# Gate and retention-gate projection pairs: Winograd product order, PSUM accumulation across products, and the surrounding head schedule

A Trainium2 kernel in Tile, reviewed for correctness before it was run.

## The reference

~~~python
import math
import jax
import jax.numpy as jnp
from jax import lax
import numpy as np
D_MODEL = 1024
BATCH = 1
SEQ = 512
DEPTH = 1
DEC_BATCH = 1
DEC_SEQ = 256
PAST_LEN = 128
N_META = 16
NORM_EPS = 1e-6
SSM_WIDTH = D_MODEL // 2
SSM_GROUP = 16
SSM_GROUPS = SSM_WIDTH // SSM_GROUP
SSM_STATE = 64
SSM_DT_MIN = 1e-3
SSM_DT_MAX = 1e-1
RET_HEADS = 4
RET_QK_DIM = 128
RET_V_DIM = 2 * RET_QK_DIM
RET_QK_WIDTH = RET_HEADS * RET_QK_DIM
RET_V_WIDTH = RET_HEADS * RET_V_DIM
RET_CHUNK = 128
ROPE_BASE = 10000.0
D_FF = ((-(-8 * D_MODEL // 3) + 255) // 256) * 256
IN_SPLITS = (SSM_WIDTH, RET_QK_WIDTH, RET_QK_WIDTH, RET_V_WIDTH, RET_V_WIDTH, D_MODEL, D_MODEL)
IN_WIDTH = sum(IN_SPLITS)
IN_SPLIT_POINTS = tuple(sum(IN_SPLITS[:i + 1]) for i in range(len(IN_SPLITS) - 1))
kernel_name = "hybrid_s5_retention_encoder"
def _rmsnorm(x, g):
    xf = x.astype(jnp.float32)
    return xf * lax.rsqrt(jnp.mean(xf * xf, axis=-1, keepdims=True) + NORM_EPS) * g.astype(jnp.float32)
def _rope(x, pos):
    half = x.shape[-1] // 2
    inv = ROPE_BASE ** (-jnp.arange(half, dtype=jnp.float32) / half)
    ang = pos[:, None] * inv[None, :]
    cos = jnp.cos(ang)[None, :, None, :]
    sin = jnp.sin(ang)[None, :, None, :]
    x1, x2 = x[..., :half], x[..., half:]
    return jnp.concatenate([x1 * cos - x2 * sin, x1 * sin + x2 * cos], axis=-1)
def _cplx_scan_combine(e1, e2):
    a1r, a1i, b1r, b1i = e1
    a2r, a2i, b2r, b2i = e2
    return (a1r * a2r - a1i * a2i,
            a1r * a2i + a1i * a2r,
            a2r * b1r - a2i * b1i + b2r,
            a2r * b1i + a2i * b1r + b2i)
def _s5_branch(u, lam_re, lam_im, log_step, b_re, b_im, c_re, c_im, d_skip):
    f32 = jnp.float32
    bsz, seq_len, _ = u.shape
    ug = u.astype(f32).reshape(bsz, seq_len, SSM_GROUPS, SSM_GROUP)
    y = ug * d_skip.astype(f32).reshape(SSM_GROUPS, SSM_GROUP)
    a_shape = (1, seq_len, SSM_GROUPS, SSM_STATE)
    for direction in range(2):
        lr = lam_re[direction].astype(f32)
        li = lam_im[direction].astype(f32)
        dt = jnp.exp(log_step[direction].astype(f32))[:, None]
        mag = jnp.exp(lr * dt)
        ab_re = mag * jnp.cos(li * dt)
        ab_im = mag * jnp.sin(li * dt)
        den = lr * lr + li * li
        nr = ab_re - 1.0
        coef_re = (nr * lr + ab_im * li) / den
        coef_im = (ab_im * lr - nr * li) / den
        br = b_re[direction].astype(f32)
        bi = b_im[direction].astype(f32)
        bb_re = coef_re[..., None] * br - coef_im[..., None] * bi
        bb_im = coef_re[..., None] * bi + coef_im[..., None] * br
        bu_re = jnp.einsum('blgh,gph->blgp', ug, bb_re)
        bu_im = jnp.einsum('blgh,gph->blgp', ug, bb_im)
        a_re = jnp.broadcast_to(ab_re, a_shape)
        a_im = jnp.broadcast_to(ab_im, a_shape)
        _, _, s_re, s_im = lax.associative_scan(
            _cplx_scan_combine, (a_re, a_im, bu_re, bu_im), reverse=(direction == 1), axis=1)
        y = (y + jnp.einsum('blgp,ghp->blgh', s_re, c_re[direction].astype(f32))
             - jnp.einsum('blgp,ghp->blgh', s_im, c_im[direction].astype(f32)))
    return y.reshape(bsz, seq_len, SSM_WIDTH)
def _decay_matrix(log_gf, log_gb, n):
    i = jnp.arange(n)[:, None]
    j = jnp.arange(n)[None, :]
    df = jnp.maximum(i - j, 0).astype(jnp.float32)
    db = jnp.maximum(j - i, 0).astype(jnp.float32)
    return jnp.where(i >= j,
                     jnp.exp(log_gf[:, None, None] * df),
                     jnp.exp(log_gb[:, None, None] * db))
def _retention(q, k, v, log_gf, log_gb):
    bsz, seq_len = q.shape[:2]
    C = RET_CHUNK
    n_chunks = (seq_len - N_META) // C
    qm, km, vm = q[:, :N_META], k[:, :N_META], v[:, :N_META]
    def chunked(t):
        return t[:, N_META:].reshape(bsz, n_chunks, C, RET_HEADS, t.shape[-1])
    qr, kr, vr = chunked(q), chunked(k), chunked(v)
    s_real = jnp.einsum('bnchd,bnshd->bnhcs', qr, kr) * _decay_matrix(log_gf, log_gb, C)
    o_real = jnp.einsum('bnhcs,bnshe->bnche', s_real, vr)
    s_meta = jnp.einsum('bchd,bshd->bhcs', qm, km) * _decay_matrix(log_gf, log_gb, N_META)
    o_meta = jnp.einsum('bhcs,bshe->bche', s_meta, vm)
    pos_c = jnp.arange(C, dtype=jnp.float32)[:, None]
    pos_m = jnp.arange(N_META, dtype=jnp.float32)[:, None]
    xs = (jnp.moveaxis(qr, 1, 0), jnp.moveaxis(kr, 1, 0), jnp.moveaxis(vr, 1, 0))
    wq_f = jnp.exp(log_gf * (pos_c + 1.0))
    wk_f = jnp.exp(log_gf * (C - 1.0 - pos_c))
    carry_f = jnp.exp(log_gf * C)[None, :, None, None]
    state0 = jnp.einsum('bshd,bshe,sh->bhde', km, vm, jnp.exp(log_gf * (N_META - 1.0 - pos_m)))
    def fwd_step(state, chunk):
        qn, kn, vn = chunk
        out = jnp.einsum('bchd,bhde,ch->bche', qn, state, wq_f)
        state = carry_f * state + jnp.einsum('bshd,bshe,sh->bhde', kn, vn, wk_f)
        return state, out
    _, o_fwd = lax.scan(fwd_step, state0, xs)
    wq_b = jnp.exp(log_gb * (C - pos_c))
    wk_b = jnp.exp(log_gb * pos_c)
    carry_b = jnp.exp(log_gb * C)[None, :, None, None]
    def bwd_step(state, chunk):
        qn, kn, vn = chunk
        out = jnp.einsum('bchd,bhde,ch->bche', qn, state, wq_b)
        state = jnp.einsum('bshd,bshe,sh->bhde', kn, vn, wk_b) + carry_b * state
        return state, out
    state_meta, o_bwd = lax.scan(bwd_step, jnp.zeros_like(state0), xs, reverse=True)
    o_meta = o_meta + jnp.einsum('bchd,bhde,ch->bche', qm, state_meta,
                                 jnp.exp(log_gb * (N_META - pos_m)))
    o_real = o_real + jnp.moveaxis(o_fwd + o_bwd, 0, 1)
    return jnp.concatenate(
        [o_meta, o_real.reshape(bsz, n_chunks * C, RET_HEADS, RET_V_DIM)], axis=1)
def _encoder(x, meta_tokens, norm_mix_g, w_in, ssm_lam_re, ssm_lam_im, ssm_log_step,
             ssm_b_re, ssm_b_im, ssm_c_re, ssm_c_im, ssm_d, w_ssm_glu, ret_decay_logit,
             w_ret_out, w_out, norm_ffn_g, w_ffn_in, w_ffn_out, norm_final_g):
    f32 = jnp.float32
    bsz, seq, _ = x.shape
    seq_len = N_META + seq
    h = jnp.concatenate(
        [jnp.broadcast_to(meta_tokens.astype(f32)[None], (bsz, N_META, D_MODEL)), x.astype(f32)], axis=1)
    pos = jnp.arange(seq_len, dtype=f32)
    for layer in range(DEPTH):
        n1 = _rmsnorm(h, norm_mix_g[layer])
        proj = n1 @ w_in[layer].astype(f32)
        u, q, k, v, g_ret, gate_a, gate_b = jnp.split(proj, IN_SPLIT_POINTS, axis=-1)
        y_ssm = jax.nn.gelu(_s5_branch(u, ssm_lam_re[layer], ssm_lam_im[layer], ssm_log_step[layer],
                                       ssm_b_re[layer], ssm_b_im[layer], ssm_c_re[layer],
                                       ssm_c_im[layer], ssm_d[layer]))
        a_val, a_gate = jnp.split(y_ssm @ w_ssm_glu[layer].astype(f32), 2, axis=-1)
        branch_a = a_val * jax.nn.sigmoid(a_gate)
        q = _rope(q.reshape(bsz, seq_len, RET_HEADS, RET_QK_DIM), pos) * (RET_QK_DIM ** -0.5)
        k = _rope(k.reshape(bsz, seq_len, RET_HEADS, RET_QK_DIM), pos)
        v = v.reshape(bsz, seq_len, RET_HEADS, RET_V_DIM)
        log_g = jax.nn.log_sigmoid(ret_decay_logit[layer].astype(f32))
        o = _retention(q, k, v, log_g[0], log_g[1])
        o = o * lax.rsqrt(jnp.mean(o * o, axis=-1, keepdims=True) + NORM_EPS)
        o = o.reshape(bsz, seq_len, RET_V_WIDTH) * jax.nn.silu(g_ret)
        branch_b = o @ w_ret_out[layer].astype(f32)
        mixed = jax.nn.sigmoid(gate_a) * branch_a + jax.nn.sigmoid(gate_b) * branch_b
        h = h + mixed @ w_out[layer].astype(f32)
        n2 = _rmsnorm(h, norm_ffn_g[layer])
        ff_gate, ff_up = jnp.split(n2 @ w_ffn_in[layer].astype(f32), 2, axis=-1)
        h = h + (jax.nn.silu(ff_gate) * ff_up) @ w_ffn_out[layer].astype(f32)
    out = _rmsnorm(h, norm_final_g)
    return out[:, N_META:].astype(x.dtype)
def setup_inputs(seed: int = 0) -> dict:
    key = jax.random.key(seed)
    ks = jax.random.split(key, 24)
    f32 = jnp.float32
    def normal(k, shape):
        return jax.random.normal(k, shape, f32)
    def dense(k, fan_in, fan_out):
        return normal(k, (DEPTH, fan_in, fan_out)) * fan_in ** -0.5
    def gain(k, shape):
        return 1.0 + 0.02 * normal(k, shape)
    ssm_shape = (DEPTH, 2, SSM_GROUPS, SSM_STATE)
    b_shape = (DEPTH, 2, SSM_GROUPS, SSM_STATE, SSM_GROUP)
    c_shape = (DEPTH, 2, SSM_GROUPS, SSM_GROUP, SSM_STATE)
    n_idx = jnp.arange(SSM_STATE, dtype=f32)
    heads = jnp.arange(RET_HEADS, dtype=f32)
    decay_init = jnp.log(2.0 ** (5.0 + heads) - 1.0)
    return {
        "x_prompt": normal(ks[0], (BATCH, SEQ, D_MODEL)),
        "x_sample": normal(ks[1], (DEC_BATCH, DEC_SEQ, D_MODEL)),
        "meta_tokens": 0.5 * normal(ks[2], (N_META, D_MODEL)),
        "norm_mix_g": gain(ks[3], (DEPTH, D_MODEL)),
        "w_in": dense(ks[4], D_MODEL, IN_WIDTH),
        "ssm_lam_re": -0.5 + 0.01 * normal(ks[5], ssm_shape),
        "ssm_lam_im": jnp.pi * n_idx + 0.01 * normal(ks[6], ssm_shape),
        "ssm_log_step": jax.random.uniform(ks[7], (DEPTH, 2, SSM_GROUPS), f32,
                                           math.log(SSM_DT_MIN), math.log(SSM_DT_MAX)),
        "ssm_b_re": normal(ks[8], b_shape) * (2 * SSM_GROUP) ** -0.5,
        "ssm_b_im": normal(ks[9], b_shape) * (2 * SSM_GROUP) ** -0.5,
        "ssm_c_re": 0.5 * normal(ks[10], c_shape),
        "ssm_c_im": 0.5 * normal(ks[11], c_shape),
        "ssm_d": normal(ks[12], (DEPTH, SSM_WIDTH)),
        "w_ssm_glu": dense(ks[13], SSM_WIDTH, 2 * D_MODEL),
        "ret_decay_logit": decay_init + 0.01 * normal(ks[14], (DEPTH, 2, RET_HEADS)),
        "w_ret_out": dense(ks[15], RET_V_WIDTH, D_MODEL),
        "w_out": dense(ks[16], D_MODEL, D_MODEL),
        "norm_ffn_g": gain(ks[17], (DEPTH, D_MODEL)),
        "w_ffn_in": dense(ks[18], D_MODEL, 2 * D_FF),
        "w_ffn_out": dense(ks[19], D_FF, D_MODEL),
        "norm_final_g": gain(ks[20], (D_MODEL,)),
    }
def reference(x_prompt, x_sample, meta_tokens, norm_mix_g, w_in, ssm_lam_re, ssm_lam_im,
              ssm_log_step, ssm_b_re, ssm_b_im, ssm_c_re, ssm_c_im, ssm_d, w_ssm_glu,
              ret_decay_logit, w_ret_out, w_out, norm_ffn_g, w_ffn_in, w_ffn_out, norm_final_g):
    params = (meta_tokens, norm_mix_g, w_in, ssm_lam_re, ssm_lam_im, ssm_log_step,
              ssm_b_re, ssm_b_im, ssm_c_re, ssm_c_im, ssm_d, w_ssm_glu, ret_decay_logit,
              w_ret_out, w_out, norm_ffn_g, w_ffn_in, w_ffn_out, norm_final_g)
    y_prompt = _encoder(x_prompt, *params)
    y_sample = _encoder(x_sample, *params)
    return (y_prompt, y_sample)
_drawn_inputs = setup_inputs
def setup_inputs(seed=0):
    import zlib
    import numpy as np
    out = dict(_drawn_inputs(seed))
    spreads = {}
    factors = {'norm_mix_g': 3.965, 'ssm_lam_re': 8.0, 'norm_ffn_g': 4.087, 'norm_final_g': 2.958}
    for name, (base, spread) in spreads.items():
        noise = np.random.default_rng([zlib.crc32(name.encode()), seed]).standard_normal(out[name].shape)
        drawn = base * np.exp(spread * noise) if base else spread * noise
        out[name] = jnp.asarray(drawn.astype(out[name].dtype))
    for name, factor in factors.items():
        out[name] = (out[name] * factor).astype(out[name].dtype)
    return out
~~~

## The kernel before

This version passed the check below.

Parts that the change does not touch are left out, as marked.

~~~python
import math
from collections import deque
import concourse.bass as bass
import concourse.tile as tile
from concourse import mybir
from concourse.masks import make_identity
F32 = mybir.dt.float32
F32R = mybir.dt.float32r
I32 = mybir.dt.int32
AF = mybir.ActivationFunctionType
ALU = mybir.AluOpType
PSUM = bass.MemoryType.PSUM
DRAM = bass.MemoryType.DRAM
D = 1024
NM = 16
SP = 512
SS = 256
NT = SP + SS
NA = NT + NM
KT = D // 128
H = 4
DV = 256
G = 32
DFF = 2816
KF = DFF // 128
EPS = 1e-6
MAGIC = 12582912.0
QSCALE = 128 ** -0.5
SPILL = 10
WR = 3
WH = 6
EARLY = (1, 2)
AH = 6
WARM = 24
NPLAIN = 20
NC = 3
PV = ((1, 0, 1, 1), (0, 0, 0, 0), (0, 0, 1, 0), (0, 1, 1, 1))
ZR = (0, 1, 0, 1)
PL = {3: (1, 1, 0, 0), 5: (1, 1, 0, 0), 6: (0, 0, 0, 0)}
PLAN = (2, 0, 3, 0, 1, 1)
GE = ((1, 1, 0, 1), (1, 1, 1, 1), (1, 1, 1, 1), (1, 0, 1, 1))
CE = ((1, 0), (1, 1), (1, 0), (1, 1))
RS = ((1, 1, 1, 0), (1, 1, 1, 1), (1, 1, 0, 1), (1, 1, 1, 1))
DE = ((1, 1, 1, 1), (1, 1, 0, 1), (1, 1, 1, 1), (1, 1, 0, 1))
VLP = (0, 1, 2)
SEQ = 'B Z0 A D KS VM F V0 KL QD F C F F V1 F V2 KT S2 F F KU ST QL KR F F O2 S1 VL F Z2 F QU S0 O1 QR F DL Z1 QS F O0 F ZL'
HALF = 3.84
E_T = (0, 0.794)
R_T = (13, 0.997)
D_T = (15, 0.629)
X_T = (45, 1.361)
S_T = (12, 5.4)
T_FREE = 82.607
C_DT = 2.446
Y_T = (73, 3.91)
N0 = 11
def build(nc, tc, I, O):
    V = nc.vector
    A = nc.scalar
    P = nc.gpsimd
    T = nc.tensor
    def pool(name, bufs=1, side=None, space=None):
        kw = {}
        if space is not None:
            kw["space"] = space
        if side is not None:
            kw["side"] = side
        if space is not DRAM:
            kw["reuse_waits"] = "tile"
        return tc.tile_pool(name=name, bufs=bufs, **kw)
    def raw(t):
# ... lines 72 to 85 left out
    def stt(out, a, s, b, op0, op1):
        V.scalar_tensor_tensor(out=out, in0=a, scalar=s, in1=b, op0=op0, op1=op1)
    def act(out, a, f, **kw):
        A.activation(out=out, in_=a, func=f, **kw)
    C3, C4 = P, P
    MUL, ADD, SUB = ALU.mult, ALU.add, ALU.subtract
# ... lines 92 to 100 left out
    uscr = dr.tile([512, 8, 99], F32, name="uscr")
    yscr = dr.tile([512, 8, 97], F32, name="yscr")
    kdscr = dr.tile([G, 16, 15, 16], F32, name="kdscr")
    fbscr = dr.tile([G // 4, 128, 2, 4, 128], F32, name="fbscr")
    kqscr = dr.tile([2 * H, 128, NA], F32, name="kqscr")
    vscr = dr.tile([H, 128, 6, DV], F32, name="vscr")
    vmscr = dr.tile([H, 2 * NM, DV], F32, name="vmscr")
    zscr = dr.tile([H, 128, 6, DV], F32, name="zscr")
    tabscr = dr.tile([H, 128, 6, 256], F32, name="tabscr")
    gascr = dr.tile([KT, 128, NT], F32, name="gascr")
    gbscr = dr.tile([KT, 128, NT], F32, name="gbscr")
    pp_cm = pool("pp", bufs=2, space=PSUM)
    pp = enter(pp_cm)
    p1_cm = pool("p1", bufs=4, space=PSUM)
    p1 = enter(p1_cm)
    def pair():
        return pp.tile([128, 2, 512], F32, name="pair", tag="pair")
    def single():
        return p1.tile([128, 512], F32, name="single", tag="single")
    cp = enter(pool("cp"))
    ident = cp.tile([128, 128], F32, name="ident")
    make_identity(nc, ident)
    mhalf = cp.tile([128, 8], F32, name="mhalf")
    P.memset(mhalf, -0.5)
    zero8 = cp.tile([128, 8], F32, name="zero8")
# ... lines 126 to 129 left out
    def load(src, p=None):
        if p is None:
            r = wk.tile([128, 1024], F32, name="wraw", tag="wraw", bufs=WR)
        else:
            r = p.tile([128, 1024], F32, name="wrax", tag="wrax")
        nc.sync.dma_start(out=r, in_=src)
        return r
    def convert(x, eng=V, p=wk, bufs=WH, tag="w"):
        hi = p.tile([128, 512], F32R, name="whi", tag=tag + "hi", bufs=bufs)
        lo = p.tile([128, 512], F32R, name="wlo", tag=tag + "lo", bufs=bufs)
        act(hi, x, AF.Copy)
        tt(eng, lo, x, raw(hi), SUB)
        return hi, lo
    def whole(src, **kw):
        box = []
        def first():
# ... lines 146 to 148 left out
    class Ops:
# ... lines 150 to 162 left out
        def two(self):
            return [self.next(), self.next()]
    srcs = [I["win"][i] for i in range(44)] + [I["wro"][i] for i in range(KT)] + [I["wglu"][i] for i in range(KT)]
    raws = {}
    gp = hp = ha = pb = None
    def fetch(*js):
        for j in js:
            if j < len(srcs) and j not in raws:
                raws[j] = load(srcs[j], w4 if j % 4 == 3 else None)
    def plain(j, eng=V):
        def first():
            fetch(j, j + 1, j + 2)
            return convert(raws[j][:, 0:512], eng)
        return [first, lambda: convert(raws[j][:, 512:1024], eng)]
    def weights():
        for i in range(NPLAIN):
# ... lines 179 to 181 left out
        rq = [ret_unit(44 + 2 * i) for i in range(4)]
        for op in ("p1", "p5", "p2", "p3", "p6", "p7", "p4"):
            yield from (rq[0][op], rq[1][op])
        for u in rq[2:]:
            yield from (u[op] for op in ("p1", "p2", "p5", "p3", "p6", "p7", "p4"))
        for j in range(52, len(srcs)):
            yield from plain(j)
    def ret_unit(j):
        es = [(V, P)[b] for b in RS[(j - 44) // 2]]
        def pieces():
            g, u = raws[j], raws[j + 1]
            return g[:, 0:512], g[:, 512:1024], u[:, 0:512], u[:, 512:1024]
        def p1():
            fetch(j, j + 1)
            a11, a12, a21, a22 = pieces()
            w = convert(a11)
            tt(es[0], a21, a21, a22, ADD)
            tt(es[1], a11, a21, a11, SUB)
            return w
        def p2():
            a11, a12, a21, a22 = pieces()
            w = convert(a12)
            tt(es[2], a12, a12, a11, SUB)
            return w
        def p6():
            a11, a12, a21, a22 = pieces()
            w = convert(a11)
            tt(es[3], a11, a22, a11, SUB)
            return w
        def p7():
            w = convert(pieces()[0])
            if j != 46:
                fetch(j + 4)
            return w
        def p4():
            w = convert(pieces()[3])
            fetch(j + 5, *((j + 6,) if j == 44 else ()))
            return w
        return {"p1": p1, "p2": p2, "p6": p6, "p7": p7, "p4": p4,
                "p3": lambda: convert(pieces()[1]), "p5": lambda: convert(pieces()[2])}
    def pair_unit(i):
        j = NPLAIN + 2 * i
        def pieces():
            g, u = raws[j], raws[j + 1]
            return g[:, 0:512], g[:, 512:1024], u[:, 0:512], u[:, 512:1024]
        def early():
            a11, a12, a21, a22 = pieces()
            tt(P, a21, a21, a22, ADD)
        early_sums[i] = early
        def p1():
            fetch(j, j + 1, j + 2)
            a11, a12, a21, a22 = pieces()
            w = convert(a11)
            if i == 0:
                early()
            tt(P, a11, a21, a11, SUB)
            return w
        def p2():
            return convert(pieces()[1])
        def p6():
            a11, a12, a21, a22 = pieces()
            w = convert(a11)
            tt(P, a12, a12, a11, SUB)
            return w
        def p3():
            a11, a12, a21, a22 = pieces()
            w = convert(a12)
            tt(P, a11, a22, a11, SUB)
            return w
        def p7():
            w = convert(pieces()[0])
            fetch(j + 4)
            return w
        def p4():
            w = convert(pieces()[3])
            if i < 11:
                if i + 1 not in early_sums:
                    units[i + 1] = pair_unit(i + 1)
                early_sums[i + 1]()
            return w
        def p5():
            w = convert(pieces()[2])
            fetch(j + 5)
            return w
        return [p1, p2, p6, p3, p7, p4, p5]
    early_sums, units = {}, {}
    def wsl(w, off, n):
        return [x[:, off % 512:off % 512 + n] for x in w[off // 512]]
    def rstd_of(ss, width, p, n=1, parts=128):
        r = p.tile([128, n], F32, name="rstd", tag="rstd", bufs=4)
        v = p.tile([128, n], F32, name="rvar", tag="rvar", bufs=4)
        y = p.tile([128, n], F32, name="rtmp", tag="rtmp", bufs=4)
# ... lines 274 to 284 left out
    def rstd_from(part, ss, p, n=1):
        r, v, y = (p.tile([128, n], F32, name=m, tag=f"{m}{n}", bufs=3) for m in ("rstd", "rvar", "rtmp"))
# ... lines 287 to 305 left out
    n1 = [n1p.tile([128, KT, n], F32R, name=f"n1{s}") for s, n in (("hi", NA + NM), ("lo", NA))]
    sp_cm = pool("sp", side="right")
    sp = enter(sp_cm)
    lgc = cp.tile([128, 8], F32, name="lgc")
    dcols = cp.tile([128, 6, 4], F32, name="dcols")
    carry = cp.tile([128, 4], F32, name="carry")
    wm = cp.tile([16, 4], F32, name="wm")
    prm = sp.tile([128, 3, G], F32, name="prm")
    Bb = sp.tile([128, 2, G, 16], F32, name="Bb")
    Cc = sp.tile([128, 2, G, 16], F32, name="Cc")
    pwE = sp.tile([128, 2, 8, G], F32, name="pwE")
    pwF = sp.tile([128, 2, 9, G], F32, name="pwF")
    Dg = sp.tile([48, 16, G], F32, name="Dg")
    dcol = sp.tile([48, G], F32, name="dcol")
    eye = sp.tile([48, 16], F32, name="eye")
    nb = [0]
    tp = []
    def tmp(n=G, dt=F32):
        nb[0] += 1
        return tp[-1].tile([128, n], dt, name=f"pt{nb[0]}", tag="pt", bufs=44 if tp[-1] is x0 else 12)
# ... lines 326 to 359 left out
    pw = sp.tile([128, 2, 9, G], F32, name="pw")
    sc = A8 = None
    def s5_params():
# ... lines 363 to 427 left out
        def powers():
            for st, n in ((1, 1), (2, 2), (4, 4)):
                ts_ = [x0.tile([128, 4, G], F32, name="pq", tag="pq", bufs=4)[:, :n] for _ in range(4)]
# ... lines 431 to 440 left out
        bts = [x0.tile([128, G, 16], F32, name="bt", tag="bt", bufs=2) for _ in range(2)]
# ... lines 442 to 487 left out
    gmix = x0.tile([128, D], F32, name="gmix")
    braw = x0.tile([128, 2, G, 16], F32, name="braw")
    xts = [x0.tile([128, D], F32, name="xt", tag="xt", bufs=7) for _ in range(7)]
    nxs = [x0.tile([128, D], F32, name="nx", tag="nx", bufs=7) for _ in range(7)]
# ... lines 492 to 518 left out
    def row_scale(i):
        n = rows[i]
        ss = x0.tile([128, 1], F32, name="ss", tag="ss", bufs=4)
# ... lines 522 to 547 left out
    def v_block(p, j, w, kh):
        for k in range(4 * kh, 4 * kh + 4):
# ... lines 550 to 552 left out
            else:
                for i in range(2):
                    mm(p, n1[0][:, k, NT:], pair_w[i], k + i == 0, k + i == KT)
    def proj_block(ps, w, c0, width, kt=KT, act_src=n1, wofs=0, by_pass=False):
        if by_pass:
            for n, (i, j) in enumerate(((0, 0), (1, 0), (0, 1))):
# ... lines 559 to 565 left out
    def banks(ps):
        return [ps[:, 0], ps[:, 1]]
    def proj_fm(ps, w, meta=0, **kw):
        for b in range(2):
            proj_block(ps[:, b], w, 384 * b, 384 + meta * b, **kw)
# ... lines 571 to 575 left out
    def u_out(m):
        us = s5.tile([128, 8, 99], F32, name="us", tag="us", bufs=2)
# ... lines 578 to 640 left out
    Vt = s5.tile([128, G, 99], F32, name="Vt")
    X = s5.tile([128, 2, G, 99], F32, name="X")
    BK = 4
    NB = G // BK
    def gbank(b, pwt, t0, Bm, neg):
        gs = slice(b * BK, (b + 1) * BK)
        er9 = s5t.tile([128, BK, 9, 16], F32, name="er", tag="er", bufs=2)
        ei9 = s5t.tile([128, BK, 9, 16], F32, name="ei", tag="ei", bufs=2)
# ... lines 649 to 657 left out
        tm = s5.tile([128, BK, 8, 16], F32, name="tm", tag="tm", bufs=1)
        tn = s5t.tile([128, BK, 8, 16], F32, name="tn", tag="tn", bufs=1)
# ... lines 660 to 667 left out
    def e_lane():
        def transposed(e):
            et = s5.tile([128, 2, BK, 128], F32, name="et", tag="et", bufs=2)
# ... lines 671 to 730 left out
    def table_lane():
        bms = [s5t.tile([128, 2, BK, 48], F32, name=f"bm{i}") for i in range(2)]
# ... lines 733 to 735 left out
        for b in range(NB + 2):
# ... lines 737 to 754 left out
            if 0 < b < NB + 1:
# ... lines 756 to 758 left out
                ks = s5t.tile([48, BK, 9, 16], F32, name="ks", tag="ks", bufs=2)
# ... lines 760 to 770 left out
    GK = 2 * math.sqrt(2 / math.pi)
    def y_lane():
# ... lines 773 to 775 left out
        def load_t(b2):
            tables(2 * b2 + 1)
            tg = s5.tile([128, 2 * BK, 128], F32, name="tg", tag="tg", bufs=2)
# ... lines 779 to 782 left out
        def load_f(b):
            tables(b)
            fb = s5.tile([128, 2, BK, 128], F32, name="fb", tag="et", bufs=2)
            nc.sync.dma_start(out=fb, in_=fbscr[b])
            return fb
        def carried(b):
            gs = slice(b * BK, (b + 1) * BK)
            sy = s5.tile([128, 2, BK, 97], F32, name="sy", tag="us", bufs=2)
# ... lines 791 to 803 left out
        for b in range(NB + 1):
# ... lines 805 to 819 left out
            if b > 0:
                c = b - 1
                psv = pss.pop(c)
                if c % 2 == 0:
                    yss[c // 2] = s5.tile([128, 2 * BK, 97], F32, name="ys", tag="ys", bufs=2)
                ys = yss[c // 2]
                t1 = s5.tile([128, BK, 97], F32, name="gt1", tag="tm", bufs=1)
# ... lines 827 to 869 left out
    def ret_tables():
        def rt(tag):
            return s5.tile([128, 2, 256], F32, name="rt", tag=tag, bufs=2)
# ... lines 873 to 895 left out
    KH = [slice(0, 4), slice(4, 8)]
    TH = [slice(0, 384), slice(384, 768)]
# ... lines 898 to 904 left out
    def n1_split(op, c, x, eng=V):
        hi, lo = nops[op]
        act(hi[:, c], x, AF.Copy)
        tt(eng, lo[:, c], x, raw(hi[:, c]), SUB)
    def sums_lane():
        for c in range(4):
            x, y = (tc_.tile([128, 384], F32, name=n, tag=n) for n in ("sx", "sy"))
            rsum(y, T1, c, P)
            rsum(x, B22, c, P)
            tt(P, x, x, y, SUB)
            rsum(y, B11, c, P)
            yield
            n1_split(T3, c, x)
            tt(P, y, y, x, ADD)
            hi, lo = (raw(t[:, c]) for t in nops[B21])
            tt(P, x, hi, y, SUB)
            tt(P, x, x, lo, ADD)
            yield
            n1_split(T2, c, y)
            n1_split(T4, c, x)
            yield
    dlg = s5.tile([128, 8], F32, name="dlg")
    midx = s5.tile([16, 1], F32, name="midx")
    rel = s5.tile([128, 2, 256], F32, name="rel")
    jrow = s5.tile([128, 256], F32, name="jrow")
# ... lines 930 to 942 left out
    def run_event(name):
        nonlocal tn1, tc_
        if name == "free":
# ... lines 946 to 952 left out
            for op in (T4, T3, T2):
                nops[op] = [tn1.tile([128, 4, 384], F32R, name=f"n1t{op}{x}") for x in ("hi", "lo")]
# ... lines 955 to 961 left out
    def bank():
        banked[0] += 1
        return pb.tile([128, 512], F32, name="bank", tag="bank")
    def small(name, bufs=1):
        return gp.tile([128, 384], F32, name=name, tag=name, bufs=bufs)
    def mm3_onto(out, l, r):
        for a, b in ((0, 0), (0, 1), (1, 0)):
            T.matmul(out, l[a], r[b], start=False, stop=False, skip_group_check=True)
    def product(op, ops, kt=4, onto=None):
        w = ws.next()
        ps = bank()[:, :384] if onto is None else onto
        for k in range(kt):
            l, r = [x[:, k * 128:(k + 1) * 128] for x in w], [x[:, k, :] for x in ops[op]]
            if onto is None:
                mm3(ps, l, r, k == 0, k == kt - 1)
            else:
                mm3_onto(ps, l, r)
        return ps
    def gate_pair(i, done):
        def prod(op):
            return product(op, nops)
        q1, u1, u2 = small("q1"), small("u1"), small("u2")
        act(q1, prod(B11), AF.Copy)
        yield
        c11 = small("c", NC)
        tt(V, c11, prod(B21), q1, ADD)
        done(i, 0, 0, c11)
        yield
        tt(V, u1, prod(T2), q1, ADD)
        yield
        c12 = small("c", NC)
        tt(V, c12, prod(B22), u1, ADD)
        yield
        tt(V, u2, prod(T3), u1, ADD)
        yield
        c21 = small("c", NC)
        tt(V, c21, prod(T4), u2, ADD)
        done(i, 1, 0, c21)
        yield
        c22 = small("c", NC)
        p5 = prod(T1)
        tt(V, c12, p5, c12, ADD)
        done(i, 0, 1, c12)
        tt(V, c22, p5, u2, ADD)
        done(i, 1, 1, c22)
        yield
    def gate_done(i, r, c, x):
        act(x, x, AF.Sigmoid)
        nc.sync.dma_start(out=(gbscr if r else gascr)[i][:, TH[c]], in_=x)
    def gate_pairs():
        for i in range(KT):
            yield from gate_pair(i, gate_done)
    st = [dict() for _ in range(H)]
    def hilo(name, shape, src, eng=V, p=None):
        p = p or hp
        hi = p.tile(shape, F32R, name=name + "hi", tag=name + "hi")
        lo = p.tile(shape, F32R, name=name + "lo", tag=name + "lo")
# ... lines 1019 to 1021 left out
    def tab(h, name, j, bufs=1, p=None):
        t = (p or hp).tile([128, 2, 256], F32, name=name, tag=name, bufs=bufs)
        nc.sync.dma_start(out=t, in_=tabscr[h][:, 2 * j:2 * j + 2])
        return t
    def rotated(i, n):
        x = (hp if i % 2 else ha).tile([128, NA], F32, name="kr", tag="qr" if i % 2 else "kr", bufs=1 + i % 2)
        s = ha.tile([128, NA], F32, name="sw", tag="sw", bufs=1)
# ... lines 1029 to 1032 left out
    def turn(x, s):
        for a, z, c in ((0, SP, 0), (SP, NT, 0), (NT, x.shape[1], SP)):
            if z > a:
                tt(P, s[:, a:z], s[:, a:z], tabs[1][:, c:c + z - a], MUL)
                tt(V, x[:, a:z], x[:, a:z], tabs[0][:, c:c + z - a], MUL)
    def k_load(h):
        if h < H:
            st[h]["kr"], st[h]["ks"] = rotated(2 * h, NA)
            st[h]["kw"] = tab(h, "wk", 2, p=ha)
    def k_turn(h):
        if h < H:
            turn(st[h]["kr"], st[h]["ks"])
    def k_rope(h):
        if h < H:
            kr = st[h]["kr"]
            tt(V, kr, kr, st[h]["ks"], ADD)
            kwT = st[h]["kw"].rearrange("p a b -> p (a b)")
            tt(P, kwT, kr[:, 0:SP], kwT, MUL)
            st[h]["kwT"] = kwT
    def k_split(h):
        st[h]["k"] = hilo("kT", [128, NT], st[h]["kr"][:, :NT])
    def q_load(h):
        if h < H:
            st[h]["qr"], st[h]["qs"] = rotated(2 * h + 1, NT)
            st[h]["wq"] = tab(h, "wq", 1, 2)
    def dm_load(h):
# ... lines 1059 to 1066 left out
    def q_split(h):
        if h < H:
            st[h]["q"] = hilo("qT", [128, NT], st[h]["qr"])
    def q_decay(h):
        qr, wq = st[h]["qr"], st[h]["wq"]
        tt(P, wq[:, 1], qr[:, 0:256], wq[:, 1], MUL)
# ... lines 1073 to 1075 left out
    VP = (2, 0, 1)
    def vr():
        return ha.tile([128, 2, DV], F32, name="vr", tag="vr", bufs=2)
# ... lines 1079 to 1086 left out
    def vm_split(h):
        vmr = st[h]["vmr"]
        tt(P, vmr[:, 0], vmr[:, 0], vmr[:, 1], ADD)
        st[h]["vm"] = hilo("vm", [16, DV], vmr[:, 0], p=ha)
        v_load(h, 1)
    def v_split(h, i):
        if i == 0:
            st[h]["v"] = [hp.tile([128, 6, DV], F32R, name=n, tag=n) for n in ("vhi", "vlo")]
        j = 2 * VP[i]
        vhi, vlo = (x[:, j:j + 2] for x in st[h]["v"])
        act(vhi, st[h]["vr", i], AF.Copy)
        tt(P if i in VLP else V, vlo, st[h]["vr", i], raw(vhi), SUB)
        if i == 0:
            v_load(h, 2)
    def k_states(h):
        kr, kwT = st[h]["kr"], st[h]["kwT"]
        ps = bank()
        for j in range(4):
            T.transpose(ps[:, j * 128:(j + 1) * 128], kwT[:, j * 128:(j + 1) * 128], ident)
        kw = hilo("kw", [128, 512], ps, p=ha)
        ps = bank()
        T.transpose(ps[:16, :128], kr[:, NT:], ident)
        kmw = ha.tile([16, 128], F32, name="kmw", tag="kmw")
        ts(V, kmw, ps[:16, :128], wm[:, h:h + 1], MUL)
        st[h]["kw"] = kw
        st[h]["km"] = hilo("km", [16, 128], kmw, p=ha)
    def states(h):
        vhi, vlo = st[h]["v"]
        kw = st[h]["kw"]
        S0 = hp.tile([128, DV], F32, name="S0", tag="S0")
        S1 = hp.tile([128, DV], F32, name="S1", tag="S1")
        Sb = hp.tile([128, DV], F32, name="Sb", tag="Sb")
        pm = bank()
        mm3(pm[:, :256], st[h]["km"], st[h]["vm"], True, True)
        act(S0, pm[:, :256], AF.Copy)
        ps = bank()
        for j in range(2):
            mm3(ps[:, :256], [x[:, j * 128:(j + 1) * 128] for x in kw], [vhi[:, j], vlo[:, j]], j == 0, j == 1)
        for j in range(2, 4):
            mm3(ps[:, 256:], [x[:, j * 128:(j + 1) * 128] for x in kw], [vhi[:, j], vlo[:, j]], j == 2, j == 3)
        stt(S1, S0, carry[:, h:h + 1], ps[:, :256], MUL, ADD)
        act(Sb, ps[:, 256:], AF.Copy)
        st[h]["S"] = (S0, S1, Sb)
    def scores(h, ch):
        khl, qhl, dm = st[h]["k"], st[h]["q"], st[h]["dm"]
# ... lines 1132 to 1136 left out
        sr = hp.tile([128, 512], F32, name="sr", tag="sr", bufs=1)
        tt(V, sr, ps, dm.rearrange("p a b -> p (a b)"), MUL)
        st[h]["s", ch] = hilo("sT", [128, 512], sr)
    def outs(h, ch):
        vhi, vlo = st[h]["v"]
        S0, S1, Sb = st[h]["S"]
        qf, qb = st[h]["qf"], st[h]["qb"]
        shl = st[h]["s", ch]
        po = bank()
        for ct in range(2):
# ... lines 1147 to 1151 left out
            if ch == 0:
                mm(o, qb[:, ql], Sb, False, False)
            mm(o, qf[:, ch, ql], (S1 if ch == 1 else S0), False, True)
        ss = hp.tile([128, 2], F32, name="ssr", tag="ssr", bufs=3)
        zo = hp.tile([128, 2, DV], F32, name="zo", tag="zo", bufs=1)
# ... lines 1157 to 1169 left out
    def t1_sum(c, eng):
        x = small(("q1", "u1", "u2")[c]) if c < 3 else hp.tile([128, 512], F32, name="sr", tag="sr", bufs=1)[:, :384]
        b1 = hp.tile([128, 2, DV], F32, name="zo", tag="zo", bufs=1).rearrange("p a b -> p (a b)")[:, :384]
        rsum(x, T1, c, eng)
        rsum(b1, B11, c, eng)
        tt(eng, x, x, b1, SUB)
        t1s[c] = x
    def b_start():
        nonlocal gp, hp, ha, pb
        leave(s5_cm)
        leave(cms["tc"])
# ... lines 1181 to 1185 left out
        gp = enter(cms["gp"])
        cms["ha"] = pool("ha", side="right")
        ha = enter(cms["ha"])
        cms["hp"] = pool("hp")
        hp = enter(cms["hp"])
        tabs.extend(ha.tile([128, SP + NM], F32, name=n) for n in ("cosT", "sinT"))
# ... lines 1192 to 1218 left out
    def stage():
        return s5.tile([128, NA], F32, name="sgst", tag="sgst", bufs=2)
# ... lines 1221 to 1255 left out
    def v_last(h):
        w = []
        pre = b_steps()
        for g in ((0, 1), (2, 3), (4, 5, 6)):
# ... lines 1260 to 1268 left out
            for p, j in zip(ps, g):
                n = 128 if j < 6 else 2 * NM
                s = small("c", NC)[:n, :DV]
                act(s, p[:n, :DV], AF.Copy)
                nc.sync.dma_start(out=vscr[h][:, j] if j < 6 else vmscr[h], in_=s)
# ... lines 1274 to 1307 left out
    def z_load(h):
        if h < H:
            z = g2.tile([128, 6, DV], F32, name="z", tag="z", bufs=2)
# ... lines 1311 to 1314 left out
    def z_start():
        nonlocal g2
        leave(cms["ha"])
        cms["g2"] = pool("g2", side="right")
        g2 = enter(cms["g2"])
        z_load(0)
        z_load(1)
    def t1_split(h, c):
        if h == 0:
            n1_split(T1, c, t1s[c])
    for h in range(H):
        calls = {
            "KS": lambda: k_split(h), "VM": lambda: vm_split(h), "Z0": lambda: z_out(h - 1, 0) if h else 0,
            "V0": lambda: v_split(h, 0), "KT": lambda: k_states(h), "QD": lambda: q_decay(h),
            "V1": lambda: v_split(h, 1), "V2": lambda: v_split(h, 2), "KL": lambda: k_load(h + 1),
            "S2": lambda: scores(h, 2), "VL": lambda: (vm_load(h + 1), v_load(h + 1, 0)),
            "ST": lambda: states(h), "KU": lambda: k_turn(h + 1), "KR": lambda: k_rope(h + 1),
            "O2": lambda: outs(h, 2), "S1": lambda: scores(h, 1), "QL": lambda: q_load(h + 1),
            "Z2": lambda: z_out(h, 2), "O1": lambda: outs(h, 1), "S0": lambda: scores(h, 0),
            "QU": lambda: q_turn(h + 1), "Z1": lambda: z_out(h, 1), "DL": lambda: dm_load(h + 1),
            "QR": lambda: q_rope(h + 1), "O0": lambda: outs(h, 0), "QS": lambda: q_split(h + 1), "F": f, "ZL": lambda: z_start() if h == H - 1 else 0,
            "A": lambda: t1_split(h, 0), "B": lambda: t1_split(h, 1), "C": lambda: t1_split(h, 2),
            "D": lambda: t1_split(h, 3),
        }
        for name in SEQ.split():
            calls[name]()
    z_out(H - 1, 0)
# ... lines 1342 to 1345 left out
    def operand(p, op):
        return [p.tile([128, 4, 384], F32R, name=f"z{op}{x}") for x in ("hi", "lo")]
    zops = {op: operand(ztp, op) for op in (B11, B21, B22, T1)}
    def z_features(h, r, c, sg):
        yield
        yield
        ps = bank()[:, :384]
        for i in range(3):
            T.transpose(ps[:, i * 128:i * 128 + 128], zs[h][:, 3 * c + i, r * 128:(r + 1) * 128], ident)
        x = sg
        tt(V, x, ps, x, MUL)
        yield
        k = 2 * (h % 2) + r
        if h < 2 and c:
            for t in zops[B11]:
                tt(V, x, x, raw(t[:, k]), SUB)
            yield
        z_split((T1 if c else B11) if h < 2 else (B22 if c else B21), k, x)
        yield
        if h >= 2 and c:
            hi, lo = zops[T1]
            e = P if ZR[k] else V
            tt(e, zr[k], x, raw(hi[:, k]), SUB)
            tt(e, zr[k], zr[k], raw(lo[:, k]), SUB)
    def z_split(op, k, x, eng=V):
        hi, lo = (t[:, k] for t in zops[op])
        act(hi, x, AF.Copy)
        tt(eng, lo, x, raw(hi), SUB)
    todo = []
    def g_done(h, r, c, x):
        s = g2.tile([128, 384], F32, name="gs", tag="gs", bufs=4)
        act(s, x, AF.Sigmoid)
        tt((V, P)[DE[h][2 * r + c]], s, x, s, MUL)
        todo.append(z_features(h, r, c, s))
    def forward():
        for t in list(todo):
            if next(t, todo) is todo:
                todo.remove(t)
    zr_cm = pool("zr")
    zrp = enter(zr_cm)
    zr = [zrp.tile([128, 384], F32, name=f"zr{i}") for i in range(4)]
    for h in range(H):
        if h:
            z_load(h + 1)
        for _ in gate_pair(h, g_done):
            forward()
    first = {}
    for op in (B11, T1):
        for m in range(2):
            first[m, op] = product(op, zops)
            forward()
    while todo:
# ... lines 1398 to 1405 left out
    glp = enter(gl_cm)
    zops.update({op: operand(zt2, op) for op in (T2, T3, T4)})
    yT = [glp.tile([128, 4, NT], F32R, name=f"yT{x}") for x in ("hi", "lo")]
    def slot(name="sgb"):
        return glp.tile([128, 2, 384], F32, name=name, tag="sgb", bufs=8)
    def small(name):
        return glp.tile([128, 384], F32, name=name, tag=name, bufs=2)
# ... lines 1413 to 1424 left out
    def sgb_load(m):
        t = slot()
        nc.sync.dma_start(out=t, in_=gbscr[m].rearrange("p (b c) -> p b c", b=2))
        sgbs.append(t)
    def gated(m, c, x):
        tt((V, P)[GE[m // 2][2 * (m % 2) + c]], sgbs[m][:, c], x, sgbs[m][:, c], MUL)
    def ret_pair(i, ps=None):
        q1, q5, u, c12 = (small(n) for n in ("q1", "q5", "u", "c12"))
        if ps:
            act(q1, ps[0], AF.Copy)
            act(q5, ps[1], AF.Copy)
            yield
        else:
            act(q1, product(B11, zops), AF.Copy)
            yield
        c = small("c")
        tt(V, c, product(B21, zops), q1, ADD)
        gated(2 * i, 0, c)
        yield
        if not ps:
            act(q5, product(T1, zops), AF.Copy)
            yield
        tt(V, c12, product(B22, zops), q5, ADD)
        yield
        tt(V, u, product(T2, zops), q1, ADD)
        tt((V, P)[CE[i][0]], c12, c12, u, ADD)
        gated(2 * i, 1, c12)
        yield
        tt(V, u, product(T3, zops), u, ADD)
        tt((V, P)[CE[i][1]], q5, q5, u, ADD)
        gated(2 * i + 1, 1, q5)
        yield
# ... lines 1457 to 1459 left out
    def y_load(m):
        yr = glp.tile([128, 8, 97], F32, name="yr", tag="yr", bufs=2)
# ... lines 1462 to 1507 left out
    mx2 = [mxps[0].tile([128, KT, 384], F32R, name=f"mx2{s}") for s in ("hi", "lo")]
    mx1 = [mxps[1].tile([128, KT, 384], F32R, name=f"mx1{s}") for s in ("hi", "lo")]
# ... lines 1510 to 1514 left out
    for m in range(KT):
        sga = glp.tile([128, 2, 384], F32, name="sga", tag="yr", bufs=2)
# ... lines 1517 to 1532 left out
    hres = hp2.tile([128, 6, D], F32, name="hres")
    gffn = hp2.tile([128, D], F32, name="gffn")
# ... lines 1535 to 1541 left out
    n2 = [[n2pa.tile([128, 4, 384], F32R, name=f"n2{op}{s}") for s in ("hi", "lo")] for op in range(2)]
# ... lines 1543 to 1546 left out
    def ffn_early(m):
        box = []
        def p1():
            box.append(load(I["wfi"][2 * m]))
            return convert(box[0][:, 0:512])
        return [p1, lambda: convert(box[0][:, 512:1024])]
    def ffn_unit(m):
        def pieces():
            g, u = boxes[m]
            return g[:, 0:512], g[:, 512:1024], u[:, 0:512], u[:, 512:1024]
# ... lines 1557 to 1559 left out
        def s2():
            a11, a12, a21, a22 = pieces()
            tt(P, a11, a21, a11, SUB)
        def p1():
            fetch2(m)
            w = convert(pieces()[0])
            s1()
            return w
        def p2():
            s2()
            return convert(pieces()[1])
        def p5():
            if m in EARLY:
                fetch2(m)
# ... lines 1574 to 1580 left out
            return w
        def p6():
            a11, a12, a21, a22 = pieces()
            w = convert(a11)
            tt(P, a11, a22, a11, SUB)
            return w
        def p4():
            w = convert(pieces()[3])
            fetch2(m + 1)
# ... lines 1590 to 1637 left out
    def rows_first(ps, j, mid):
        b1 = wx.tile([128, 4, 128], F32, name="b1", tag="b1", bufs=3)
# ... lines 1640 to 1646 left out
    def rows_second(ps, j, nx, mid):
# ... lines 1648 to 1652 left out
        x3, x4 = (wx.tile([128, 4, 128], F32, name="xc", tag="xc", bufs=2) for _ in range(2))
# ... lines 1654 to 1680 left out
    def row_stats(i):
        nx = wx.tile([128, D], F32, name="nx2", tag="nx2", bufs=2)
        ss = wx.tile([128, 1], F32, name="ss", tag="ss", bufs=4)
# ... lines 1684 to 1693 left out
    for i in range(6):
        if i == 3:
# ... lines 1696 to 1698 left out
            n2 += [[n2pb.tile([128, 4, 384], F32R, name=f"n2{op}{s}") for s in ("hi", "lo")]
# ... lines 1700 to 1729 left out
    def small(name, bufs=1):
        return f1.tile([128, 384], F32, name=name, tag=name, bufs=bufs)
# ... lines 1732 to 1749 left out
    ffscr = dr.tile([SPILL, 128, NT], F32, name="ffscr")
    def prod(op, onto=None):
        return product(op, n2, onto=onto)
    def gate(c11):
        sA = small("sA")
        act(sA, c11, AF.Sigmoid)
        tt(V, sA, c11, sA, MUL)
        return sA
    def pair_sum(ps, q1):
        c11 = small("c11", 3)
        tt(V, c11, ps, q1, ADD)
# ... lines 1761 to 1820 left out
    for m in range(KF):
        fr = fp.tile([128, NT], F32, name="fr", tag="fr", bufs=KF - SPILL)
# ... lines 1823 to 1838 left out
    for n in ("ahi", "alo"):
        f2r.tile([128, 384], F32R, name=n, tag=n, bufs=AH)
    def fback():
        return f2r.tile([128, NT], F32, name="fback", tag="fback", bufs=SPILL)
    def w21():
        return f2r.tile([128, 1024], F32, name="w21", tag="w21", bufs=6)
# ... lines 1845 to 1850 left out
    def halves_of(a, w, stage):
        ahi = f2r.tile([128, 384], F32R, name="ahi", tag="ahi", bufs=AH)
        whi = wk.tile([128, 512], F32R, name="whi", tag="whi", bufs=WH)
# ... lines 1854 to 1860 left out
        def rest():
            alo = f2r.tile([128, 384], F32R, name="alo", tag="alo", bufs=AH)
            wlo = wk.tile([128, 512], F32R, name="wlo", tag="wlo", bufs=WH)
# ... lines 1864 to 1867 left out
    class Pair:
# ... lines 1869 to 1872 left out
        def load(self, hf):
# ... lines 1874 to 1878 left out
            else:
                t = f2r.tile([128, 1024], F32, name="w20", tag="w20", bufs=3)
# ... lines 1881 to 1952 left out
    def slot8(i):
        return pc.tile([128, 512], F32, name=f"acc{i % 8}", tag=f"acc{i % 8}")
# ... lines 1955 to 1960 left out
    fss = f2.tile([128, 12], F32, name="fss")
# ... lines 1962 to 1964 left out
    def row_tile():
        return f2.tile([128, 512], F32, name="yq", tag="yq", bufs=7)
    def finish(i, r, spare=False, qs=(0, 1)):
        for q in qs:
            yo = row_tile()
# ... lines 1970 to 1976 left out
    def square(h, s):
        yo = f2.tile([128, 512], F32, name="yo", tag="yo", bufs=1)
# ... lines 1979 to 1998 left out
    late = deque()
    rs = {}
    def upper_scales():
        r = rstd_from(fss[:, 0:3], fss[:, 6:9], f2, 3)
        for i in range(3):
            rs[i] = r[:, i:i + 1]
    for g in groups:
        last = g is groups[-1]
# ... lines 2007 to 2036 left out
    for i in range(3):
# ... lines 2038 to 2040 left out
        if i == 0:
            upper_scales()
            finish(1, rs[1], spare=True)
            finish(0, rs[0], qs=(0,))
        accumulate(P4, i, ps)
        rs[3 + i] = second_half(3 + i, h21(i))
        if i == 0:
            finish(0, rs[0], qs=(1,))
            finish(2, rs[2])
        if i == 1:
            finish(3, rs[3])
            tt(V, h22(2), h22(2), gfin[:, 512:], MUL)
        elif i == 2:
            tt(V, h21(2), h21(2), gfin[:, 0:512], MUL)
            finish(4, rs[4])
    yo = [row_tile() for _ in range(2)]
    ts(V, yo[1], h22(2), rs[5][:, 0:1], MUL)
    rows_out(5, 1, yo[1])
    act(yo[0], h21(2), AF.Copy, scale=rs[5][:, 0:1])
    rows_out(5, 0, yo[0])
    man.__exit__(None, None, None)
    while ctx:
        leave(ctx[-1])
def layout(x):
# ... lines 2065 to 2079 left out
    parts += [tv[h] for h in range(H)]
    for m in range(KT):
        parts += [fga[m:m + 1], fgb[m:m + 1]]
    parts.append(fm(g))
# ... lines 2084 to 2133 left out
def kernel(**inputs):
# ... lines 2135 to 2138 left out
    ins = {k: nc.dram_tensor(f"in_{k}", a.shape, F32, kind="ExternalInput").ap() for k, a in arrays.items()}
    outs = {
        "yp": nc.dram_tensor("out_yp", (SP, D), F32, kind="ExternalOutput").ap(),
        "ys": nc.dram_tensor("out_ys", (SS, D), F32, kind="ExternalOutput").ap(),
# ... lines 2143 to 2148 left out
~~~

## The change

The change reorders the seven Winograd products of `gate_pair` to B11, B21, T1, T2, B22, T3, T4, so that T2, T3 and T4 accumulate in the PSUM bank of B11 and B22 accumulates in the bank of T1. This replaces several VectorE additions with accumulating matmuls, and lets c21 be read straight from PSUM. `pair_unit` prepares the weights in the same new order, and the T1 operand is completed before the first filler step. The meta-token key work moves into its own early step `KM`, and one output row block finishes a step later.

~~~diff
--- before.py
+++ after.py
@@ -42,9 +42,9 @@
 CE = ((1, 0), (1, 1), (1, 0), (1, 1))
 RS = ((1, 1, 1, 0), (1, 1, 1, 1), (1, 1, 0, 1), (1, 1, 1, 1))
 DE = ((1, 1, 1, 1), (1, 1, 0, 1), (1, 1, 1, 1), (1, 1, 0, 1))
 VLP = (0, 1, 2)
-SEQ = 'B Z0 A D KS VM F V0 KL QD F C F F V1 F V2 KT S2 F F KU ST QL KR F F O2 S1 VL F Z2 F QU S0 O1 QR F DL Z1 QS F O0 F ZL'
+SEQ = 'B Z0 A C D KS VM KM F V0 KL QD F F F V1 F V2 KT S2 F F KU ST QL KR F F O2 S1 VL F Z2 F QU S0 O1 QR F DL Z1 QS F O0 F ZL'
 HALF = 3.84
 E_T = (0, 0.794)
 R_T = (13, 0.997)
 D_T = (15, 0.629)
@@ -237,18 +237,20 @@
             tt(P, a11, a21, a11, SUB)
             return w
         def p2():
             return convert(pieces()[1])
+        def p5():
+            a11, a12, a21, a22 = pieces()
+            w = convert(a21)
+            tt(P, a12, a12, a11, SUB)
+            return w
         def p6():
             a11, a12, a21, a22 = pieces()
             w = convert(a11)
-            tt(P, a12, a12, a11, SUB)
+            tt(P, a11, a22, a11, SUB)
             return w
         def p3():
-            a11, a12, a21, a22 = pieces()
-            w = convert(a12)
-            tt(P, a11, a22, a11, SUB)
-            return w
+            return convert(pieces()[1])
         def p7():
             w = convert(pieces()[0])
             fetch(j + 4)
             return w
@@ -257,14 +259,11 @@
             if i < 11:
                 if i + 1 not in early_sums:
                     units[i + 1] = pair_unit(i + 1)
                 early_sums[i + 1]()
-            return w
-        def p5():
-            w = convert(pieces()[2])
             fetch(j + 5)
             return w
-        return [p1, p2, p6, p3, p7, p4, p5]
+        return [p1, p2, p5, p6, p3, p7, p4]
     early_sums, units = {}, {}
     def wsl(w, off, n):
         return [x[:, off % 512:off % 512 + n] for x in w[off // 512]]
     def rstd_of(ss, width, p, n=1, parts=128):
@@ -977,38 +976,44 @@
             else:
                 mm3_onto(ps, l, r)
         return ps
     def gate_pair(i, done):
-        def prod(op):
-            return product(op, nops)
-        q1, u1, u2 = small("q1"), small("u1"), small("u2")
-        act(q1, prod(B11), AF.Copy)
-        yield
-        c11 = small("c", NC)
+        def prod(op, onto=None):
+            return product(op, nops, onto=onto)
+        def out():
+            return small("c", NC)
+        q1, q5, u2 = small("q1"), small("u1"), small("u2")
+        u = prod(B11)
+        act(q1, u, AF.Copy)
+        yield
+        c11 = out()
         tt(V, c11, prod(B21), q1, ADD)
-        done(i, 0, 0, c11)
-        yield
-        tt(V, u1, prod(T2), q1, ADD)
-        yield
-        c12 = small("c", NC)
-        tt(V, c12, prod(B22), u1, ADD)
-        yield
-        tt(V, u2, prod(T3), u1, ADD)
-        yield
-        c21 = small("c", NC)
-        tt(V, c21, prod(T4), u2, ADD)
-        done(i, 1, 0, c21)
-        yield
-        c22 = small("c", NC)
-        p5 = prod(T1)
-        tt(V, c12, p5, c12, ADD)
-        done(i, 0, 1, c12)
-        tt(V, c22, p5, u2, ADD)
-        done(i, 1, 1, c22)
-        yield
-    def gate_done(i, r, c, x):
-        act(x, x, AF.Sigmoid)
-        nc.sync.dma_start(out=(gbscr if r else gascr)[i][:, TH[c]], in_=x)
+        done(i, 0, 0, c11, c11)
+        yield
+        y = prod(T1)
+        act(q5, y, AF.Copy)
+        yield
+        prod(T2, u)
+        act(u2, u, AF.Copy)
+        yield
+        prod(B22, y)
+        c12 = out()
+        tt(V, c12, y, u2, ADD)
+        done(i, 0, 1, c12, c12)
+        yield
+        prod(T3, u)
+        c22 = out()
+        tt(V, c22, u, q5, ADD)
+        done(i, 1, 1, c22, c22)
+        yield
+        prod(T4, u)
+        done(i, 1, 0, u, out)
+        yield
+    def gate_done(i, r, c, x, o):
+        if callable(o):
+            o = o()
+        act(o, x, AF.Sigmoid)
+        nc.sync.dma_start(out=(gbscr if r else gascr)[i][:, TH[c]], in_=o)
     def gate_pairs():
         for i in range(KT):
             yield from gate_pair(i, gate_done)
     st = [dict() for _ in range(H)]
@@ -1098,18 +1103,18 @@
         tt(P if i in VLP else V, vlo, st[h]["vr", i], raw(vhi), SUB)
         if i == 0:
             v_load(h, 2)
     def k_states(h):
-        kr, kwT = st[h]["kr"], st[h]["kwT"]
+        kwT = st[h]["kwT"]
         ps = bank()
         for j in range(4):
             T.transpose(ps[:, j * 128:(j + 1) * 128], kwT[:, j * 128:(j + 1) * 128], ident)
-        kw = hilo("kw", [128, 512], ps, p=ha)
+        st[h]["kw"] = hilo("kw", [128, 512], ps, p=ha)
+    def k_meta(h):
         ps = bank()
-        T.transpose(ps[:16, :128], kr[:, NT:], ident)
+        T.transpose(ps[:16, :128], st[h]["kr"][:, NT:], ident)
         kmw = ha.tile([16, 128], F32, name="kmw", tag="kmw")
         ts(V, kmw, ps[:16, :128], wm[:, h:h + 1], MUL)
-        st[h]["kw"] = kw
         st[h]["km"] = hilo("km", [16, 128], kmw, p=ha)
     def states(h):
         vhi, vlo = st[h]["v"]
         kw = st[h]["kw"]
@@ -1324,9 +1329,9 @@
             n1_split(T1, c, t1s[c])
     for h in range(H):
         calls = {
             "KS": lambda: k_split(h), "VM": lambda: vm_split(h), "Z0": lambda: z_out(h - 1, 0) if h else 0,
-            "V0": lambda: v_split(h, 0), "KT": lambda: k_states(h), "QD": lambda: q_decay(h),
+            "V0": lambda: v_split(h, 0), "KT": lambda: k_states(h), "KM": lambda: k_meta(h), "QD": lambda: q_decay(h),
             "V1": lambda: v_split(h, 1), "V2": lambda: v_split(h, 2), "KL": lambda: k_load(h + 1),
             "S2": lambda: scores(h, 2), "VL": lambda: (vm_load(h + 1), v_load(h + 1, 0)),
             "ST": lambda: states(h), "KU": lambda: k_turn(h + 1), "KR": lambda: k_rope(h + 1),
             "O2": lambda: outs(h, 2), "S1": lambda: scores(h, 1), "QL": lambda: q_load(h + 1),
@@ -1371,12 +1376,12 @@
         hi, lo = (t[:, k] for t in zops[op])
         act(hi, x, AF.Copy)
         tt(eng, lo, x, raw(hi), SUB)
     todo = []
-    def g_done(h, r, c, x):
+    def g_done(h, r, c, x, o):
         s = g2.tile([128, 384], F32, name="gs", tag="gs", bufs=4)
         act(s, x, AF.Sigmoid)
-        tt((V, P)[DE[h][2 * r + c]], s, x, s, MUL)
+        tt(V if callable(o) else (V, P)[DE[h][2 * r + c]], s, x, s, MUL)
         todo.append(z_features(h, r, c, s))
     def forward():
         for t in list(todo):
             if next(t, todo) is todo:
@@ -2047,11 +2052,11 @@
         if i == 0:
             finish(0, rs[0], qs=(1,))
             finish(2, rs[2])
         if i == 1:
-            finish(3, rs[3])
             tt(V, h22(2), h22(2), gfin[:, 512:], MUL)
         elif i == 2:
+            finish(3, rs[3])
             tt(V, h21(2), h21(2), gfin[:, 0:512], MUL)
             finish(4, rs[4])
     yo = [row_tile() for _ in range(2)]
     ts(V, yo[1], h22(2), rs[5][:, 0:1], MUL)
~~~

## The check

The check is the build for the chip, then a run in the instruction-level simulator with its race detector on. The run must end, and the outputs must be finite and agree with the reference within bounds. The ways it can end:

A. it passes
B. a data race: two accesses to the same memory (SBUF, PSUM or DRAM) that nothing orders, a PSUM bank conflict among them
C. a semaphore race: a wait that different increments can meet, or an increment or clear that is not ordered with a wait and can change what the wait sees
D. deadlock or hang: instructions wait on each other for ever, whether the build finds the cycle, the simulator stops, or the run times out
E. NaN or inf turns up in an output or on the way
F. wrong values: finite, but they differ from the reference by more than the check allows
G. a read of memory that was never written or still holds another tile's data, or an access out of bounds
H. the build refuses the kernel: no space, an operand or instruction that the hardware rules do not allow, or a check of the builder such as low-precision accumulation
I. the chip stops the program with an error

## The review, before the run

**Weights.** The list is now `[p1, p2, p5, p6, p3, p7, p4]`, matching the product order.
- The in-place chain gives a11 = S2 in p1, a12 = A12−S2 in p5, a11 = A22−S2 in p6, then p3, p7 and p4 convert.
- Each overwrite follows the conversion of the old value.
- `fetch(j + 4)` follows the last read of `g` (p7). `fetch(j + 5)` follows the last read of `u` (p4). Slot reuse is safe.

**Algebra.** u holds P1, then P1+P6, then +P7, then +P4. y holds P5, then P5+P3.
- c11 = P2+q1, c12 = y+u2, c22 = u+q5, c21 = u. All four are right, with T4 stored negated as before.

**PSUM.** The first product of u and of y starts its own bank, and `mm3_onto` uses `start=False`.
- The Trainium skill's "PSUM — Partial Sum Buffer" page says such a write adds where the bit is set. Nothing else starts a group in a bank that is still held.
- The copies to q1, q5 and u2 are ordered against the next accumulation by Tile.
- u stays live for seven steps and y for three. Slots come from the free pool, so the other banks can keep rotating. The pool size is not shown, which leaves a small deadlock risk.

**T1 operand.** The third product needs all of T1. `A C D` and `B` now precede the first `F`, so the splits come first. The scratch tiles with tags q1, u1 and u2 are read before `gate_pair` writes those tags.

**`KM`.** It reads `kr[:, NT:]` before `KL` loads the next head. `km` is used in `ST` before the next `KM` rewrites it. Safe.

**`c` slots.** There are still at most four per pair on three buffers, and c12 is held for less time than before. Safe.

**Engines.** c21 is now a PSUM operand, and `g_done` forces V when `o` is callable, so GpSimd never touches PSUM. The multiply has one PSUM input.

**`finish(3)` at i == 2.** `rs[3]` is set at i == 0. Safe.

**Order of the `done` calls: least trust.** The old order was (0,0), (1,0), then (0,1) and (1,1) together. The new order is (0,0), (0,1), (1,1), (1,0). `gate_done` does not care, but `g_done` appends to `todo` a generator that depends on order.
- For h < 2 and c = 1, `z_features` runs `for t in zops[B11]: tt(V, x, x, raw(t[:, k]), SUB)` with `k = 2 * (h % 2) + r`.
- That slice is written only by the (r, c=0) generator, through `z_split(B11, k, x)`.

`forward()` runs after each of the seven steps and advances every entry once. Call the run after step n Fn.
- A generator's first two advances only yield. The third does the transposes and multiply. The fourth does the subtraction or the split.
- Old: (1,0) is appended at step 6 and splits at F9. (1,1) is appended at step 7 and subtracts at F10. The write comes first.
- New, r = 0: (0,0) is appended at step 2 and splits at F5. (0,1) is appended at step 5 and subtracts at F8. Still correct.
- New, r = 1: (1,1) is appended at step 6 and subtracts at F9. (1,0) is appended at step 7 and splits at F10. The read comes first.

For h = 0 the read is `zops[B11][:, 1]`, and for h = 1 it is `[:, 3]`. Neither slice has been written when the subtraction is traced.

Tile derives dependencies from program order. It sees a read with no producer and then a write that must wait for that read, so it cannot repair this. The tile already has its slot from the k = 0 write, so no slot wait delays the read either.

The bytes belong to an earlier pool's tile or were never written. The simulator refuses the former. For h ≥ 2 the c = 1 path reads `zops[T1]`, which the earlier heads wrote, so it is not affected.

No line closes this suspicion: `z_features` and `forward` are unchanged, and nothing delays (1,1).

Chances: A 3%, B 2%, C 1%, D 4%, E 9%, F 3%, G 74%, H 3%, I 1%.

Forecast: G

## The result

The version read memory that it had not written, or went out of bounds.

~~~text
RuntimeError: Attempt to read data for sbuf tensor z0hi_5551 (id: 818) accessed memory that's potentially conflicting with
  - kr_4243 (line 1032, 
~~~

## The repair

A later version passed the same check. Against the failing version:

~~~diff
--- before.py
+++ after.py
@@ -1370,24 +1370,27 @@
         if h >= 2 and c:
             hi, lo = zops[T1]
             e = P if ZR[k] else V
             tt(e, zr[k], x, raw(hi[:, k]), SUB)
             tt(e, zr[k], zr[k], raw(lo[:, k]), SUB)
     def z_split(op, k, x, eng=V):
         hi, lo = (t[:, k] for t in zops[op])
         act(hi, x, AF.Copy)
         tt(eng, lo, x, raw(hi), SUB)
-    todo = []
+    todo, held = [], []
     def g_done(h, r, c, x, o):
         s = g2.tile([128, 384], F32, name="gs", tag="gs", bufs=4)
         act(s, x, AF.Sigmoid)
         tt(V if callable(o) else (V, P)[DE[h][2 * r + c]], s, x, s, MUL)
-        todo.append(z_features(h, r, c, s))
+        held.append(z_features(h, r, c, s))
+        if (r, c) != (1, 1):
+            todo.extend(reversed(held))
+            held.clear()
     def forward():
         for t in list(todo):
             if next(t, todo) is todo:
                 todo.remove(t)
     zr_cm = pool("zr")
     zrp = enter(zr_cm)
     zr = [zrp.tile([128, 384], F32, name=f"zr{i}") for i in range(4)]
     for h in range(H):
         if h:
~~~

## Which parts matter

Each of these was run through the same check:

- only the part of the repair at lines 1379 to 1379 (from `todo = []`) of the failing version: read memory that it had not written, or went out of bounds, as before

## Why

**The fault.** The change moves the `done` calls of `gate_pair`. Before it, the calls came as (0,0) at step 2, (1,0) at step 6, then (0,1) and (1,1) at step 7. After it, they come as (0,0) at step 2, (0,1) at step 5, (1,1) at step 6 and (1,0) at step 7.

`gate_done` does not depend on that order. `g_done` does, because it appends a `z_features` generator to `todo`. For `h < 2 and c` the generator runs `for t in zops[B11]:` with `tt(V, x, x, raw(t[:, k]), SUB)`, where `k = 2 * (h % 2) + r`. The only writer of that slice is the (r, 0) generator of the same head, through `z_split((T1 if c else B11) ...)`.

**The order of events.** `forward()` runs once after each step and advances every entry once. Call the run after step n Fn, with step 8 being the first step of the next head.

- The first two advances of a generator only yield. The third makes the transposes and the multiply. The fourth makes the subtraction (c = 1) or the split (c = 0).
- Before the change, (1,0) split at F9 and (1,1) subtracted at F10.
- After the change, (1,1) is appended at step 6 and subtracts at F9. (1,0) is appended at step 7 and splits at F10.
- For r = 0 the order stays right: the split is at F5 and the subtraction at F8.

For head 0 the early read is of slice k = 1 of the B11 operand. The tile already holds its slot, because (0,0) wrote slice 0 at F5. Slice 1 is still unwritten, and Tile orders accesses to the same bytes by the order in which the code issues them. A read issued before its producer has no write of its data to wait for, and the later write is made to wait for the read.

The message fits. `z0hi` is a name that `operand` builds from `f"z{op}{x}"`, which fits B11 if B11 is 0 (its value is not printed). The conflicting owner is `kr_4243`, a tile made by `rotated`. The tool refused a read of bytes in `z0hi` that still counted as `kr`'s.

**The repair.** It puts each new generator into `held`, and releases `held` only when `(r, c) != (1, 1)`.

- (0,0) and (0,1) go to `todo` at once, as before.
- (1,1) waits one step. At step 7, `held` is [(1,1), (1,0)], and `todo.extend(reversed(held))` puts (1,0) first.
- Both reach their fourth advance at F10. `forward()` walks `todo` in order, so the split of (1,0) is issued before the subtraction of (1,1).

This restores the true dependency, so it is a cure and not a way to quiet the check. The same order now holds for head 1 and slice 3.

Three lines of `g_done` carry the cure: the `held.append`, the condition and the reversed extend. By the count above, `reversed` is needed, since without it the subtraction would come first within F10 (not run). `held.clear()` stops a generator from being entered twice.

The run of `todo, held = [], []` alone failed as before. That line only declares the list. The `g_done` lines without it would use an undefined name (not run).

**Not settled.** The message is cut off: it shows neither the reading line nor the slice. That head 0, slice 1 is the first offender comes from the count, not from the tool. No run separates the other parts of the change, but they stay in place in the version that passed.

## On a chip

By the code, yes: VectorE would subtract leftover bytes (the tool named an old `kr` tile for the read it refused) instead of the B11 operand, so slice 1 (and slice 3 in head 1) of the T1 operand and everything computed from it would be wrong. The later write waits for this read, so timing would not rescue it. This rests on the code and the simulator's message; no run on a chip is shown.

## The review in hindsight

The review named the cause and the letter. The deciding step was to treat the order of the `done` calls as an interface. It noted that `gate_done` "does not care", while `g_done` "appends to `todo` a generator that depends on order", and then counted the advances: (1,1) "subtracts at F9" and (1,0) "splits at F10".

It also closed the two ways out. Tile cannot order a read whose producer is issued later, and no slot wait delays the read, because the k = 0 write had already given the tile its slot. That left a read of bytes that the producer had not yet written, which is G.

It offered two origins for the bytes, "an earlier pool's tile or were never written". The tool showed the first, with `kr_4243` as the owner. The review's other findings on algebra, PSUM reuse and the schedule agree with the repaired version, which keeps all those parts and passes.

## What to carry to other kernels

When a change reorders the calls to a callback, check every callback that can be passed in, above all one that queues deferred work. Count, for each queued generator, the step at which it writes and the step at which its consumer reads, and include the order within one round. A scheduler that takes dependencies from the order of issue cannot mend a consumer issued before its producer, and a tile that already has its slot may still have unwritten slices.
